# A change to a kernel

A Trainium2 kernel in raw Bass. Each change is traced through the code before it is run; then its result is given, and at the end why.

## The inputs

From the reference program:

~~~python
D_MODEL = 1024
BATCH = 1
SEQ = 512
DEPTH = 1
N_META = 16
BLOCK_Q = 128
A_HEADS = 8
A_HEAD_DIM = 64
A_WIDTH = A_HEADS * A_HEAD_DIM
IDX_HEADS = 8
IDX_DIM = 64
TOPK_MAX = 256
B_HEADS = 8
B_NOPE = 64
B_ROPE = 32
B_V = 64
B_WIDTH = B_HEADS * B_V
Q_LORA = 256
KV_LORA = 128
ROPE_THETA = 10000.0
REL_BUCKETS = 32
REL_MAX_DIST = 128
D_MIX = A_WIDTH + B_WIDTH
IN_SPLITS = (
    A_WIDTH,
    A_WIDTH,
    A_WIDTH,
    A_WIDTH,
    IDX_HEADS * IDX_DIM,
    IDX_DIM,
    IDX_HEADS,
    Q_LORA,
    KV_LORA,
    B_ROPE,
    B_WIDTH,
)
D_IN = sum(IN_SPLITS)
IN_OFFSETS = tuple(int(v) for v in np.cumsum(IN_SPLITS)[:-1])
ALPHA = (2.0 * DEPTH) ** 0.25
BETA = (8.0 * DEPTH) ** -0.25
LN_EPS = 1e-5
RMS_EPS = 1e-6
NEG = float(np.finfo(np.float32).min)
kernel_name = "hymba_dsa_mla_deepnorm"
_drawn_inputs = setup_inputs
def setup_inputs(seed: int = 0) -> dict:
    key = jax.random.key(seed)
    ks = jax.random.split(key, 16)
    f32 = jnp.float32
    nrm = lambda k, shape: jax.random.normal(k, shape, dtype=f32)
    return {
        "x": nrm(ks[0], (BATCH, SEQ, D_MODEL)),
        "meta_tokens": nrm(ks[1], (N_META, D_MODEL)),
        "ln_emb_g": 1.0 + 0.02 * nrm(ks[2], (D_MODEL,)),
        "ln_emb_b": 0.02 * nrm(ks[3], (D_MODEL,)),
        "w_in": nrm(ks[4], (DEPTH, D_MODEL, D_IN)) * D_MODEL ** -0.5,
        "w_uq": nrm(ks[5], (DEPTH, Q_LORA, B_HEADS * (B_NOPE + B_ROPE))) * Q_LORA ** -0.5,
        "q_norm_g": 1.0 + 0.02 * nrm(ks[6], (DEPTH, Q_LORA)),
        "w_ukv": nrm(ks[7], (DEPTH, KV_LORA, B_HEADS * (B_NOPE + B_V))) * KV_LORA ** -0.5,
        "kv_norm_g": 1.0 + 0.02 * nrm(ks[8], (DEPTH, KV_LORA)),
        "rel_bias": 0.2 * nrm(ks[9], (REL_BUCKETS, A_HEADS)),
        "w_out": nrm(ks[10], (DEPTH, D_MIX, D_MODEL)) * (D_MIX ** -0.5) * BETA,
        "ln_post_g": 1.0 + 0.02 * nrm(ks[11], (DEPTH, D_MODEL)),
        "ln_post_b": 0.02 * nrm(ks[12], (DEPTH, D_MODEL)),
    }
def setup_inputs(seed=0):
    import zlib
    import numpy as np
    out = dict(_drawn_inputs(seed))
    spreads = {}
    factors = {'ln_emb_g': 2.732,
     'ln_emb_b': 2.824,
     'q_norm_g': 8.0,
     'kv_norm_g': 8.0,
     'rel_bias': 8.0,
     'ln_post_g': 2.829,
     'ln_post_b': 2.887}
    for name, (base, spread) in spreads.items():
        noise = np.random.default_rng([zlib.crc32(name.encode()), seed]).standard_normal(out[name].shape)
        drawn = base * np.exp(spread * noise) if base else spread * noise
        out[name] = __import__('jax').numpy.asarray(drawn.astype(out[name].dtype))
    for name, factor in factors.items():
        out[name] = (out[name] * factor).astype(out[name].dtype)
    return out
~~~

## The kernel

This version passes the check below. Parts that the changes do not touch are left out, as marked.

~~~python
import math
from contextlib import ExitStack
import concourse.bass as bass
import concourse.mybir as mybir
import numpy as np
F32 = mybir.dt.float32
F32R = mybir.dt.float32r
BF16 = mybir.dt.bfloat16
ALU = mybir.AluOpType
ACT = mybir.ActivationFunctionType
AX_X = mybir.AxisListType.X
P = 128
D = 1024
DC = D // P
META = 16
NQ = 512
T = META + NQ
# ... lines 18 to 24 stand in the diff
ROPE = 32
QL = 256
KVL = 128
# ... lines 28 to 30 left out
BUCKETS = 32
# ... lines 32 to 34 left out
SCALE_A = HD ** -0.5
SCALE_B = (HD + ROPE) ** -0.5
# ... lines 37 to 40 left out
QA, KA, VA, GA, QI, KI, WI, CQ, CKV, KPE, GB = 0, 512, 1024, 1536, 2048, 2560, 2624, 2632, 2888, 3016, 3048
CHUNKS = [(128 * j, min(128, T - 128 * j)) for j in range(5)]
NK = [META + 128 * (i + 1) for i in range(QT)]
POFF = [0, 144, 416, 816]
PW = 1344
SOFF = [800, 0, 1024, 272]
UNITS = [[3, 1, 0], [2]]
CO = [0, 512, 912, 1184, 1328]
IOFF = [896, 1024, 512, 0]
IW = 1280
# ... lines 51 to 63 stand in the diff
SLOT, PREV = [], []
_pos, _owner = 0, {}
for _b in BLOCKS:
    if _b in WIDE and _pos % 2:
        _pos += 1
    if _b in EXTRA:
        SLOT.append(RING + EXTRA.index(_b))
        PREV.append(None)
        continue
    SLOT.append(_pos % RING)
# ... lines 74 to 83 stand in the diff
    order, loaded = [], [0]
    def need(block, extra=0):
        while loaded[0] < len(BLOCKS) and (loaded[0] <= NB[block] or extra):
            prev = PREV[loaded[0]]
            if (prev is not None and ("J",) + last_reader(prev) not in order
                    or BLOCKS[loaded[0]] in EXTRA and ("S", 2 * HEADS - 1) not in order):
                assert loaded[0] > NB[block], (block, BLOCKS[prev])
                break
            extra -= loaded[0] > NB[block]
# ... lines 93 to 122 stand in the diff
            job("qi", h // 2 + 2)
    for c in range(3, DC):
# ... lines 125 to 138 left out
    va = [(g, t) for g in range(2) for t in range(5)]
# ... lines 140 to 207 left out
    order.append(("LNC", QT - 1))
    return order
# ... lines 210 to 223 stand in the diff
LAST_JOB = [NJ[last_reader(_b)] for _b in range(len(BLOCKS))]
LAST_IN_JOB = max(n for n, j in enumerate(JOBS) if j[0] != "out")
TOPK_OPS = 2 * QT
def build(nc, x, meta, ln_emb_g, ln_emb_b, rel_bias, ln_post_g, ln_post_b, weights, gains, onehot, cos_t,
          sin_t, out):
    vec_dram = nc.dram_tensor("bias_vector", (HEADS, VECW), F32, kind="Internal").ap()
    bias_dram = nc.dram_tensor("bias_by_distance", (HEADS, P, VECW), F32, kind="Internal").ap()
    ctx = ExitStack()
    with ctx:
        def sb(name, shape, dt=F32, into=None):
            return (into or ctx).enter_context(nc.sbuf_tensor(name, shape, dt))
        def sem(name):
            return ctx.enter_context(nc.semaphore(name))
        res = sb("res", [P, QT, D])
        hh = sb("hh", [P, DC, T], F32R)
        hl = sb("hl", [P, DC, T], F32R)
        raw = sb("raw", [P, RAW, DC, P])
        wh = sb("wh", [P, DC, RING * P], F32R)
        wl = sb("wl", [P, DC, RING * P], F32R)
        pr = sb("pr", [P, 2, PW])
        pt = sb("pt", [P, 2, PW])
        mix = sb("mix", [P, DC, NQ])
# ... lines 246 to 249 left out
        ident = sb("ident", [P, P])
        identb = sb("identb", [P, P], BF16)
        causal = sb("causal", [P, 144], BF16)
        tmp = sb("tmp", [P, 2, NQ])
        wi = sb("wi", [P, QT, HEADS])
        top8 = sb("top8", [P, QT, 8])
        st = sb("st", [P, 5, 2, 6])
# ... lines 257 to 264 stand in the diff
        rden = sb("rden", [P, 2, 4])
        gain = sb("gain", [P, 2 * DC + 3])
        gcol, bcol = gain[:, 0:DC], gain[:, DC:2 * DC]
        qg, kvg = gain[:, 2 * DC:2 * DC + 2], gain[:, 2 * DC + 2:2 * DC + 3]
        rb = sb("rb", [BUCKETS, HEADS])
        wit = sb("wit", [HEADS, NQ])
        eps_ln = sb("eps_ln", [P, 1])
        eps_rms = sb("eps_rms", [P, 1])
        with ExitStack() as latent:
            k_b = sb("k_b", [96, 2, T], into=latent)
            q_b = sb("q_b", [96, 2, NQ], into=latent)
            cqh = sb("cqh", [P, 2, NQ], F32R, latent)
            cql = sb("cql", [P, 2, NQ], F32R, latent)
            ckh = sb("ckh", [P, T], F32R, latent)
            ckl = sb("ckl", [P, T], F32R, latent)
            qpe = sb("qpe", [P, 2, NQ], into=latent)
            cos_sb = sb("cos_sb", [P, T], into=latent)
            sin_sb = sb("sin_sb", [P, T], into=latent)
# ... lines 283 to 286 left out
        bias = sb("bias", [P, HEADS, T], into=sparse)
        ks = sb("ks", [P, 2, 2, T], F32R, sparse)
        pad = sb("pad", [P, 1152], into=sparse)
        with ExitStack() as index:
# ... lines 291 to 297 stand in the diff
        oh_sb = iw[0:BUCKETS, 0:VECW]
        vec_sb = mix[0:HEADS, 0:2, :].rearrange("p a n -> p (a n)")[:, 0:VECW]
        ps_s = ctx.enter_context(nc.psum_tensor("ps_s", [P, 1536], F32))
        ps_t = ctx.enter_context(nc.psum_tensor("ps_t", [P, 1024], F32))
        ps_o = ctx.enter_context(nc.psum_tensor("ps_o", [P, 512], F32))
        ps_j = ctx.enter_context(nc.psum_tensor("ps_j", [P, 2, 512], F32))
# ... lines 304 to 308 left out
        raw_in = [sem(f"raw_in{s}") for s in range(RAW)]
        vec_out = sem("vec_out")
# ... lines 311 to 314 left out
        y_out = sem("y_out")
        made = sem("made")
# ... lines 317 to 322 stand in the diff
        stats = sem("stats")
        root = sem("root")
        xn_done = sem("xn_done")
        x_t = sem("x_t")
        h_aff = sem("h_aff")
        h_high = sem("h_high")
        h_high_act = sem("h_high_act")
# ... lines 330 to 332 left out
        h_low = sem("h_low")
        meta_s = sem("meta_s")
        vec_mm = sem("vec_mm")
        vec_cp = sem("vec_cp")
        job_mm = sem("job_mm")
# ... lines 338 to 345 stand in the diff
        wi_cp = sem("wi_cp")
        i_mm = sem("i_mm")
# ... lines 348 to 363 left out
        ln_s = sem("ln_s")
        y_done = sem("y_done")
# ... lines 366 to 379 stand in the diff
        def ring_of(high, b):
            buf, slot = (wh if high else wl), SLOT[b]
            if slot >= RING:
                buf, slot = (wxh if high else wxl), slot - RING
            return cells(buf[:, :, slot * P:slot * P + P], b)
        def low_made(eng, b):
            eng.wait_ge(w_low, LOW_BY_DVE[:b + 1].count(False))
            if any(LOW_BY_DVE[:b + 1]):
                eng.wait_ge(w_low_dve, LOW_BY_DVE[:b + 1].count(True))
        def slot_free(eng, b):
            if PREV[b] is not None:
# ... lines 391 to 398 stand in the diff
        def high_part(act, b):
            act.wait_ge(raw_in[b % RAW], 16 * (b // RAW + 1))
            slot_free(act, b)
            act.activation(ring_of(True, b), raw_of(b), ACT.Copy).then_inc(w_high, 1)
# ... lines 403 to 409 left out
        def k_free(act, n):
            if n:
                act.wait_ge(s_mm, 2 * (HEADS + 2 * n))
            else:
# ... lines 414 to 420 stand in the diff
        def _(sp):
            sp.dma_start(x_meta, meta).then_inc(x_in[4], 16)
# ... lines 423 to 427 left out
            for b in range(len(BLOCKS)):
                if b >= RAW:
                    low_made(sp, b - RAW)
                sp.dma_start(raw_of(b), cells(weights[b], b)).then_inc(raw_in[b % RAW], 16)
# ... lines 432 to 440 stand in the diff
                    sp.dma_start(emb_b, ln_emb_b.partition_broadcast(P)).then_inc(emb_in, 16)
            sp.wait_ge(t_mm, 6 * HEADS)
# ... lines 443 to 450 left out
        def _(pool):
            pool.memset(ident[:, :], 0.0).then_inc(made, 1)
# ... lines 453 to 459 stand in the diff
            pool.affine_select(out=identb[:, :], in_=identb[:, :], compare_op=ALU.not_equal, fill=1.0, base=0,
                               pattern=[[-1, P]], channel_multiplier=1).then_inc(made, 1)
# ... lines 462 to 497 left out
        def _(act):
# ... lines 499 to 501 left out
            for n in range(6):
# ... lines 503 to 506 left out
                if n:
                    t, r = TILES[n - 1]
                    src = x_meta if t == 4 else res[:, t, :]
                    act.wait_ge(shift, 2 * n)
# ... lines 511 to 536 stand in the diff
                    j = NJ[kind, n, m]
                    bank = ps_j[:, j % 2, :]
# ... lines 539 to 553 stand in the diff
                            act.activation(qs[0:HD, n % 2, e, :], bank[HD * e:HD * e + HD, :], ACT.Copy,
                                           scale=SCALE_A).then_inc(job_act, 1)
# ... lines 556 to 561 stand in the diff
                        act.activation(v_b[0:r, m, :], bank[0:r, :], ACT.Copy).then_inc(job_act, 1)
                    elif kind == "qn":
# ... lines 564 to 588 left out
                elif stage == "BIAS":
                    act.wait_ge(rep_out, 16)
# ... lines 591 to 615 stand in the diff
                elif stage == "I":
                    h = arg[0]
                    if h == 2:
                        act.dma_start(bias_dram.rearrange("h p k -> p h k"),
                                      bass.AP(vec_dram.tensor, 0, [[0, P], [VECW, HEADS], [1, VECW]])).then_inc(rep_out, 16)
                    for u in range(3):
# ... lines 622 to 629 stand in the diff
                elif stage == "X":
# ... lines 631 to 676 left out
        def _(dve):
# ... lines 678 to 704 left out
            dve.tensor_tensor(mt, mt, bcol[:, :].unsqueeze(2).broadcast_to((P, DC, META)), ALU.add).then_inc(meta_s, 1)
            dve.wait_ge(meta_s, 2)
# ... lines 707 to 724 stand in the diff
                    j = NJ[kind, n, m]
# ... lines 726 to 743 stand in the diff
                                              ki[HD * v:HD * v + HD, v, s].bitcast(F32),
                                              ALU.subtract).then_inc(job_dve, 1)
# ... lines 746 to 777 left out
                    elif kind == "out":
# ... lines 779 to 781 left out
                        if n < 4:
                            dve.scalar_tensor_tensor(out=y, in0=y, scalar=ALPHA, in1=bank[:, 0:256], op0=ALU.mult,
                                                     op1=ALU.add).then_inc(job_dve, 1)
# ... lines 785 to 820 stand in the diff
                        dve.wait_ge(wi_cp, 1)
                        dve.wait_ge(made, 10)
# ... lines 823 to 913 left out
                elif stage == "LNB":
                    t = arg[0]
                    dve.wait_ge(job_dve, BY_DVE[NJ["out", 7, t] + 1])
# ... lines 917 to 923 stand in the diff
                                             in1=rstd[:, t:t + 1], op0=ALU.mult, op1=ALU.mult).then_inc(shift, 1)
# ... lines 925 to 933 left out
        def _(pe):
            pe.wait_ge(made, 2)
            pe.wait_ge(xn_done, 1)
            for c in range(DC):
                last = pe.transpose(ps_t[:, c * META:(c + 1) * META], x_meta[:, c * P:(c + 1) * P],
                                    ident[0:META, 0:META])
            last.then_inc(x_t, 1)
# ... lines 941 to 948 stand in the diff
                    pe.wait_ge(h_aff, c - 3)
                for t in range(QT):
                    last = pe.transpose(hbank(c)[:, t * P:(t + 1) * P], res[:, t, c * P:(c + 1) * P], ident[:, :])
                last.then_inc(x_t, 1)
            pe.wait_ge(made, 10)
            pe.wait_ge(meta_s, 4)
            def passes(dst, weights, states, rows, flip=False, ready=None, part=(True, True)):
                (wa, wb), (ha, hb) = weights, states
                n, count = 0, 3 * len(rows)
                for r in rows:
                    if ready:
                        ready(r)
                    for w, h in ((wa, ha), (wa, hb), (wb, ha)):
                        a, b = (h(r), w(r)) if flip else (w(r), h(r))
                        last = pe.matmul(dst, a, b, start=n == 0 and part[0], stop=n == count - 1 and part[1])
                        n += 1
                return last
            def both(high, low_, f):
                return (lambda r: f(high, r)), (lambda r: f(low_, r))
            def output_part(n, m, start, end):
# ... lines 969 to 976 left out
                return passes(dst, both(high, low_, lambda x, i: x[:, 2 * i:2 * i + 2, s:s + P]),
                              both(hh, hl, lambda x, i: x[:, base + i, m * P:m * P + P]), range(start, end),
                              flip=True, ready=ready if n in (0, 4, 5) and m == 0 else None, part=(start == 0, end == 4))
            for stage, *arg in ORDER:
# ... lines 981 to 987 stand in the diff
                    output_part(n, 0, 0, 3)
                elif stage == "J":
                    kind, n, m = arg
                    j = NJ[kind, n, m]
# ... lines 992 to 1019 stand in the diff
                        if kind == "qpe" and n == 0 and m == 0:
                            pe.wait_ge(low_act, 2)
# ... lines 1022 to 1028 left out
                    elif kind == "uv":
                        t0, r = CHUNKS[m]
                        if m == 0:
                            pe.wait_ge(low_act, 3)
                            pe.wait_ge(low_dve, 3)
                        last = passes(bank[0:r, :].rearrange("p (a n) -> p a n", a=4),
# ... lines 1035 to 1054 stand in the diff
                    last.then_inc(wi_mm, 1)
# ... lines 1056 to 1066 stand in the diff
                        pe.wait_ge(job_dve, BY_DVE[n])
                    for u, tiles in enumerate([[3], [2, 0], [1]]):
# ... lines 1069 to 1077 left out
                elif stage == "S":
# ... lines 1079 to 1081 left out
                    if g < HEADS and e == 0:
                        n = NJ["kn", p, 1] + 1
                        pe.wait_ge(job_act, BY_ACT[n])
# ... lines 1085 to 1091 stand in the diff
                        pe.wait_ge(job_dve, BY_DVE[n])
                        if p == 0:
                            pe.wait_ge(masked, QT + 1)
                    for u, tiles in enumerate(UNITS):
# ... lines 1096 to 1118 left out
                        last.then_inc(s_mm, 1)
                elif stage == "TP":
# ... lines 1121 to 1130 stand in the diff
                    last.then_inc(t_mm, 1)
                    if g:
# ... lines 1133 to 1168 left out
def weight_blocks(w_in, w_uq, w_ukv, w_out):
    got = np.zeros((len(BLOCKS), P, DC, P), np.float32)
    win = w_in[0].reshape(DC, P, -1).transpose(1, 0, 2)
    wout = w_out[0].reshape(DC, P, -1).transpose(1, 0, 2)
    wuq = w_uq[0].reshape(2, P, HEADS, HD + ROPE).transpose(1, 0, 2, 3)
# ... lines 1174 to 1183 stand in the diff
                got[b, :, 2 * g:2 * g + 2] = pe.reshape(P, 2, P)
                got[b, :, 4 + 2 * g:6 + 2 * g] = pe[..., swap].reshape(P, 2, P)
        elif kind in ("uv", "uqk"):
            if kind == "uv":
                got[b, :, 0:4] = wukv[:, :, HD:].reshape(P, 4, P)
            for p, (block, row) in enumerate(UP):
# ... lines 1190 to 1197 stand in the diff
        else:
            first = {"cq": CQ + n * P, "ckv": CKV, "qi": QI + n * P, "va": VA + n * P, "qa": QA + n * P,
# ... lines 1200 to 1203 left out
    half = BUCKETS // 2
# ... lines 1205 to 1232 left out
~~~

## The check

Each version is built for the chip and then run in the instruction-level simulator with its race detector on. The run must end, and the outputs must be finite and agree with the reference within bounds. A version can fail by a data race, a semaphore race, a deadlock, NaN or inf, wrong values, a read of memory that it has not written, or a refusal by the build. The simulator fills memory that was never written with NaN and refuses most reads of bytes that still belong to an earlier tile. The race detector takes semaphore waits and drains, with what follows from them, as order. Queue order serves between TensorE's matmuls and transposes, except in the row-tile case below; on another engine it does not order a compute instruction's write after an earlier compute instruction's read, whatever the distance. It also counts as data races, when nothing orders them, two engines on one PSUM bank and 32-partition quadrant, reads included; two matmuls from different row tiles of one tiling mode into one bank and quadrant; and two Pool instructions in which different Q7 cores both read or both write the same 16 partitions, the cores being counted from each operand's start partition. A wait on an engine's compute instruction covers its earlier compute instructions. Most reads of SBUF or PSUM bytes last written under another tensor's name are refused, padding included.

## Change 1, to the kernel above

~~~diff
--- before.py
+++ after.py
@@ -18,7 +18,6 @@
 QT = NQ // P
 TILES = [(4, META), (0, P), (1, P), (2, P), (3, P)]
 CUT = (512, 512, 512, 320)
-HIGH_BY_DVE = (2, 4, 6)
 HEADS = 8
 HD = 64
 PAIRS = HEADS // 2
@@ -51,13 +50,13 @@
 VECW = 656
 RING = 4
 RAW = 3
-BLOCKS = ([("cq", 0), ("cq", 1), ("ckv", 0), ("kpe", 0), ("ki", 0)] + [("qi", p) for p in range(PAIRS)]
+BLOCKS = ([("cq", 0), ("cq", 1), ("ckv", 0), ("kk", 0)] + [("qi", p) for p in range(PAIRS)]
           + [("gate", c) for c in range(DC)] + [("uqpe", 0), ("uv", 0), ("uqk", 1)])
 BLOCKS += [("va", 0), ("va", 1), ("va", 2), ("va", 3), ("uqk", 3)]
 for _p in range(PAIRS):
     BLOCKS += [("qa", _p), ("ka", _p)]
 BLOCKS += [("out", g) for g in range(8)]
-WIDE = {("cq", 0), ("ckv", 0), ("va", 0), ("va", 2)}
+WIDE = {("va", 0), ("va", 2)}
 EXTRA = [("out", 4), ("out", 5)]
 NB = {b: n for n, b in enumerate(BLOCKS)}
 UP = [(("uv", 0), 4), (("uqk", 1), 0), (("uqk", 1), 3), (("uqk", 3), 0)]
@@ -74,10 +73,11 @@
     PREV.append(_owner.get(_pos % RING))
     _owner[_pos % RING] = len(SLOT) - 1
     _pos += 1
-LOW_BY_DVE = [b in (("out", 0), ("out", 2), ("out", 4)) for b in BLOCKS]
+LOW_BY_DVE = [b in (("cq", 1), ("out", 0), ("out", 2), ("out", 4)) for b in BLOCKS]
+HIGH_BY_DVE = [b in (("cq", 0), ("cq", 1)) for b in BLOCKS]
 def last_reader(b):
     kind, n = BLOCKS[b]
-    return {"cq": ("cq", 0, 4), "ckv": ("ckv", 0, 4), "kpe": ("ckv", 0, 4), "ki": ("ki", 0, 1),
+    return {"ckv": ("ckv", 0, 1), "kk": ("kk", 0, 1),
             "uqpe": ("qpe", 1, 1), "uv": ("kn", 0, 1), "uqk": ("kn", 2 if n == 1 else 3, 1), "va": ("va", n // 2, 4),
             "ka": ("ka", n, 1), "out": ("out", n, 3)}.get(kind, (kind, n, 0))
 def schedule():
@@ -93,30 +93,32 @@
             order.append(("W", loaded[0]))
             loaded[0] += 1
     def job(kind, n=0, m=0, extra=1):
-        block = {"cq": ("cq", 1), "ckv": ("kpe", 0), "ki": ("ki", 0), "qpe": ("uqpe", 0), "uv": ("uv", 0),
+        block = {"cq": ("cq", 1), "ckv": ("ckv", 0), "kk": ("kk", 0), "qpe": ("uqpe", 0), "uv": ("uv", 0),
                  "qn": UP[n % PAIRS][0], "kn": UP[n % PAIRS][0], "va": ("va", 2 * n + 1)}.get(kind, (kind, n))
         need(block)
         order.append(("J", kind, n, m))
         need(block, extra)
-    for t in range(5):
-        job("cq", 0, t)
-    for t in range(5):
-        job("ckv", 0, t)
-        if t in (1, 4):
-            order.append(("RES", t // 4))
-    order.append(("RMS",))
-    job("ki", 0, 0)
-    job("ki", 0, 1)
+    job("cq", 0)
+    job("cq", 1)
+    order.append(("VEC",))
+    for m in range(2):
+        job("ckv", 0, m)
+    for m in range(2):
+        job("kk", 0, m)
+    order.append(("SS", 0))
     job("qi", 0)
+    order.append(("SS", 1))
+    order.append(("RES", 0))
+    job("qi", 1)
+    order.append(("RES", 1))
+    job("gate", 0)
     order.append(("RES", 2))
-    job("qi", 1)
-    order.append(("RES", 3))
-    order.append(("LOW", 0))
-    job("gate", 0)
-    order.append(("LOW", 1))
+    order.append(("WI",))
     rounds = list(range(ROUNDS))
     for h in range(HEADS):
         order.append(("I", h))
+        if h == 1:
+            order.append(("RES", 3))
         if h in (2, 4):
             job("gate", h // 2)
         if h in (1, 3):
@@ -210,14 +212,14 @@
 ORDER = schedule()
 JOBS = [s[1:] for s in ORDER if s[0] == "J"]
 NJ = {j: n for n, j in enumerate(JOBS)}
-EMPTY = {"cq": (1, 0), "ckv": (1, 0), "ki": (2, 2), "qi": (2, 2), "gate": (1, 0), "qpe": (0, 1), "uv": (1, 0),
+EMPTY = {"cq": (1, 1), "ckv": (1, 1), "kk": (4, 2), "qi": (2, 2), "gate": (1, 0), "qpe": (0, 1), "uv": (1, 0),
          "qn": (1, 1), "kn": (1, 1), "va": (1, 0), "qa": (2, 2), "ka": (4, 4), "out": (0, 1)}
 BY_ACT, BY_DVE = [0], [0]
 for _j in JOBS:
     BY_ACT.append(BY_ACT[-1] + EMPTY[_j[0]][0])
     BY_DVE.append(BY_DVE[-1] + EMPTY[_j[0]][1])
-BLOCK_OF = {"cq": lambda n, m: [("cq", 0), ("cq", 1)], "ckv": lambda n, m: [("ckv", 0), ("kpe", 0)],
-            "ki": lambda n, m: [("ki", 0)], "qpe": lambda n, m: [("uqpe", 0)], "uv": lambda n, m: [("uv", 0)],
+BLOCK_OF = {"cq": lambda n, m: [("cq", 0), ("cq", 1)], "ckv": lambda n, m: [("ckv", 0)],
+            "kk": lambda n, m: [("kk", 0)], "qpe": lambda n, m: [("uqpe", 0)], "uv": lambda n, m: [("uv", 0)],
             "qn": lambda n, m: [UP[n][0]], "kn": lambda n, m: [UP[n][0]],
             "va": lambda n, m: [("va", 2 * n), ("va", 2 * n + 1)]}
 MIXED = [s[1] for s in ORDER if s[0] == "MIX"]
@@ -257,8 +259,7 @@
         mv = sb("mv", [P, 5, 2])
         rstd = sb("rstd", [P, 5])
         nmr = sb("nmr", [P, 5])
-        sq = sb("sq", [P, 2, 5])
-        rq = sb("rq", [P, 2, 5])
+        ones = sb("ones", [P, P])
         mx = sb("mx", [P, 2, 4])
         nm = sb("nm", [P, 2, 4])
         den = sb("den", [P, 2, 4])
@@ -291,7 +292,10 @@
             ki = sb("ki", [P, 2, T], F32R, index)
             ci = sb("ci", [P, NQ], into=index)
         v_a = sb("v_a", [P, 5, HEADS * HD])
-        low = pr[:, :, :].rearrange("p b n -> p (b n)")[:, 0:5 * 456].rearrange("p (t n) -> p t n", t=5)
+        latent_t = mix[:, 2:DC, :].rearrange("p a n -> p (a n)")
+        cq_t, ckv_t = latent_t[:, 0:2 * NQ].rearrange("p (c n) -> p c n", c=2), latent_t[:, 2 * NQ:2 * NQ + T]
+        rq, rkv = latent_t[:, 2 * NQ + T:3 * NQ + T], latent_t[:, 3 * NQ + T:3 * NQ + 2 * T]
+        cq_sq, ckv_sq = pr[:, 0, 0:2 * NQ].rearrange("p (c n) -> p c n", c=2), pr[:, 1, 0:T]
         x_meta = pt[0:META, 1, 0:D]
         emb_g, emb_b = pt[:, 0, 0:D], pt[:, 1, 0:D]
         post_g, post_b = pr[:, 0, 0:D], pr[:, 1, 0:D]
@@ -317,6 +321,7 @@
         w_low = sem("w_low")
         w_low_dve = sem("w_low_dve")
         w_high = sem("w_high")
+        w_high_dve = sem("w_high_dve")
         scaled = sem("scaled")
         res_done = sem("res_done")
         zeroed = sem("zeroed")
@@ -338,8 +343,9 @@
         job_act = sem("job_act")
         job_dve = sem("job_dve")
         rope_t = sem("rope_t")
-        ssq = sem("ssq")
-        low_t = sem("low_t")
+        ss_mm = sem("ss_mm")
+        rms_r = sem("rms_r")
+        normed = sem("normed")
         low_act = sem("low_act")
         low_dve = sem("low_dve")
         wi_mm = sem("wi_mm")
@@ -366,14 +372,15 @@
         bn_s = sem("bn_s")
         eps = sem("eps")
         kp = sem("kp")
+        kp_swap = sem("kp_swap")
         def hbank(c):
-            return (ps_s[:, 512:1024], ps_o[:, :], ps_t[:, 512:1024], ps_j[:, 1, :])[c % 4]
-        def lbank(k):
-            return (ps_s if k % 2 == 0 else ps_t)[:, 0:T]
+            return (ps_s[:, 512:1024], ps_o[:, :], ps_t[:, 512:1024], ps_s[:, 1024:1536])[c % 4]
+        def vec_bank(n):
+            return (ps_s[0:HEADS, 0:512], ps_t[0:HEADS, P:P + VECW - 512])[n]
         def cells(buf, b):
             kind = BLOCKS[b][0]
             rows = {"uv": 7, "uqk": 6 if BLOCKS[b][1] == 1 else 3}.get(kind, DC)
-            cols = {"kpe": 72, "ki": HD}.get(kind, P)
+            cols = {"kk": HD + ROPE + HEADS}.get(kind, P)
             return buf[:, 0:rows, 0:cols]
         def raw_of(b):
             return cells(raw[:, b % RAW, :, :], b)
@@ -391,8 +398,13 @@
                 eng.wait_ge(job_mm, LAST_JOB[PREV[b]] + 1)
             if SLOT[b] >= RING:
                 eng.wait_ge(s_neg, 4 * HEADS)
+        def high_made(eng, b):
+            if HIGH_BY_DVE[b]:
+                eng.wait_ge(w_high_dve, HIGH_BY_DVE[:b + 1].count(True))
+            else:
+                eng.wait_ge(w_high, HIGH_BY_DVE[:b + 1].count(False))
         def low_part(eng, b, done):
-            eng.wait_ge(w_high, b + 1)
+            high_made(eng, b)
             slot_free(eng, b)
             eng.tensor_tensor(ring_of(False, b), raw_of(b), ring_of(True, b).bitcast(F32),
                               ALU.subtract).then_inc(done, 1)
@@ -414,7 +426,8 @@
                 act.wait_ge(s_mm, 2 * HEADS)
                 act.wait_ge(job_mm, NJ["kn", PAIRS - 1, 1] + 1)
                 act.wait_ge(rope_t, 2)
-                act.wait_ge(low_dve, 5)
+                act.wait_ge(low_dve, 3)
+                act.wait_ge(kp, 4)
                 act.wait_ge(qpe_in, 32 * PAIRS)
         block = ctx.enter_context(nc.Block())
         @block.sync
@@ -432,9 +445,6 @@
                 if b == 3:
                     sp.dma_start(cos_sb[:, :], cos_t).then_inc(tab_in, 16)
                     sp.dma_start(sin_sb[:, :], sin_t).then_inc(tab_in, 16)
-                if b == 5:
-                    sp.wait_ge(vec_cp, 2)
-                    sp.dma_start(vec_dram, vec_sb).then_inc(vec_out, 16)
                 if b == 4:
                     sp.wait_ge(x_t, DC + 1)
                     sp.dma_start(emb_g, ln_emb_g.partition_broadcast(P)).then_inc(emb_in, 16)
@@ -453,7 +463,7 @@
             pool.wait_ge(made, 1)
             pool.affine_select(out=ident[:, :], in_=ident[:, :], compare_op=ALU.not_equal, fill=1.0, base=0,
                                pattern=[[-1, P]], channel_multiplier=1).then_inc(made, 1)
-            for buf, value in ((identb[:, :], 0.0), (causal[:, :], 0.0), (ci[:, :], 0.0), (sq[:, :, :], 1.0),
+            for buf, value in ((identb[:, :], 0.0), (causal[:, :], 0.0), (ci[:, :], 0.0), (ones[:, :], 1.0),
                                (mask[:, :], 0.0)):
                 pool.memset(buf, value).then_inc(made, 1)
             pool.wait_ge(made, 7)
@@ -511,26 +521,15 @@
                     act.activation(src[0:r, :], src[0:r, :], ACT.Identity, bias=nmr[0:r, t:t + 1],
                                    scale=rstd[0:r, t:t + 1]).then_inc(xn_done, 1)
             act.wait_ge(par_in, 32)
-            high_part(act, 0)
             for c in range(DC):
                 act.wait_ge(x_t, c + 2)
-                if c >= 2:
-                    act.wait_ge(h_low, c - 1)
-                act.activation(tmp[:, c % 2, :], hbank(c), ACT.Identity, bias=bcol[:, c:c + 1],
-                               scale=gcol[:, c:c + 1]).then_inc(h_aff, 1)
-                if c not in HIGH_BY_DVE:
-                    act.wait_ge(h_aff, c + 1)
-                    act.activation(hh[:, c, META:T], tmp[:, c % 2, :], ACT.Copy).then_inc(h_high_act, 1)
-                if c == 2:
-                    high_part(act, 1)
-            for n in range(2):
-                act.wait_ge(vec_mm, n + 1)
-                w = (512, VECW - 512)[n]
-                act.activation(vec_sb[:, 512 * n:512 * n + w], ps_s[0:HEADS, 1024 * n:1024 * n + w],
-                               ACT.Copy).then_inc(vec_cp, 1)
+                act.activation(hh[:, c, META:T], hbank(c), ACT.Identity, bias=bcol[:, c:c + 1],
+                               scale=gcol[:, c:c + 1]).then_inc(h_high, 1)
+                if c == 4:
+                    high_part(act, 2)
             for stage, *arg in ORDER:
                 if stage == "W":
-                    if arg[0] >= 2:
+                    if arg[0] >= 3:
                         high_part(act, arg[0])
                 elif stage == "J":
                     kind, n, m = arg
@@ -539,15 +538,23 @@
                     if EMPTY[kind][0]:
                         act.wait_ge(job_mm, j + 1)
                     if kind == "cq":
-                        r = CHUNKS[m][1]
-                        act.activation(low[0:r, m, 0:QL], bank[0:r, 0:QL], ACT.Copy).then_inc(job_act, 1)
+                        act.activation(cq_t[:, n, :], bank, ACT.Copy).then_inc(job_act, 1)
                     elif kind == "ckv":
-                        r = CHUNKS[m][1]
-                        act.activation(low[0:r, m, QL:QL + 200], bank[0:r, 0:200], ACT.Copy).then_inc(job_act, 1)
-                    elif kind == "ki":
+                        act.activation(ckv_t[:, 264 * m:264 * m + 264], bank[:, 0:264], ACT.Copy).then_inc(job_act, 1)
+                    elif kind == "kk":
                         for v in range(2):
                             act.activation(ki[HD * v:HD * v + HD, v, 264 * m:264 * m + 264], bank[0:HD, 0:264],
                                            ACT.Copy).then_inc(job_act, 1)
+                        act.activation(k_b[HD:HD + ROPE, 1, 264 * m:264 * m + 264], bank[HD:HD + ROPE, 0:264],
+                                       ACT.Copy).then_inc(job_act, 1)
+                        a, b = (META, 0) if m == 0 else (0, 264 - META)
+                        act.activation(wit[:, b:b + 264 - a], bank[HD + ROPE:HD + ROPE + HEADS, a:264],
+                                       ACT.Copy).then_inc(job_act, 1)
+                        if m:
+                            half = ROPE // 2
+                            act.wait_ge(job_act, BY_ACT[j + 1])
+                            act.dma_start(k_b[HD:HD + half, 0, :], k_b[HD + half:HD + ROPE, 1, :]).then_inc(kp_swap, 16)
+                            act.dma_start(k_b[HD + half:HD + ROPE, 0, :], k_b[HD:HD + half, 1, :]).then_inc(kp_swap, 16)
                     elif kind in ("qi", "qa"):
                         q_free(act, kind, n)
                         for e in range(2):
@@ -556,6 +563,8 @@
                     elif kind == "gate":
                         if n == 0:
                             act.wait_ge(vec_out, 16)
+                        if n == 2:
+                            act.wait_ge(low_dve, 3)
                         act.activation(mix[:, n, :], bank, ACT.Silu).then_inc(job_act, 1)
                     elif kind == "uv":
                         r = CHUNKS[m][1]
@@ -591,25 +600,31 @@
                     act.wait_ge(s_mm, 2 * HEADS)
                     act.wait_ge(job_mm, NJ["kn", PAIRS - 1, 1] + 1)
                     act.wait_ge(rope_t, 2)
-                    act.wait_ge(low_dve, 5)
+                    act.wait_ge(low_dve, 3)
+                    act.wait_ge(kp, 4)
                     act.wait_ge(qpe_in, 32 * PAIRS)
                     spread_bias(0)
-                elif stage == "RMS":
-                    act.wait_ge(ssq, 10)
-                    for k, n in enumerate((QL, KVL)):
-                        act.activation(rq[:, k, :], sq[:, k, :], ACT.Sqrt, bias=eps_rms[:, 0:1],
-                                       scale=1.0 / n).then_inc(root, 1)
-                elif stage == "LOW":
-                    for c in range(2) if arg[0] == 0 else ():
-                        act.wait_ge(low_t, c + 1)
-                        act.activation(cqh[:, c, :], lbank(c)[:, META:T], ACT.Copy,
-                                       scale=qg[:, c:c + 1]).then_inc(low_act, 1)
-                    if arg[0] == 0:
-                        continue
-                    act.wait_ge(low_t, 3)
-                    act.activation(ckh[:, :], lbank(2), ACT.Copy, scale=kvg[:, 0:1]).then_inc(low_act, 1)
-                    act.wait_ge(low_t, 4)
-                    act.activation(wit[:, :], lbank(3)[64:72, META:T], ACT.Copy).then_inc(low_act, 1)
+                elif stage == "VEC":
+                    act.wait_ge(vec_mm, 2)
+                    for n in range(2):
+                        w = (512, VECW - 512)[n]
+                        act.activation(vec_sb[:, 512 * n:512 * n + w], vec_bank(n), ACT.Copy).then_inc(vec_cp, 1)
+                    act.wait_ge(vec_cp, 2)
+                    act.dma_start(vec_dram, vec_sb).then_inc(vec_out, 16)
+                elif stage == "SS" and arg[0] == 0:
+                    act.wait_ge(ss_mm, 1)
+                    act.activation(rq, ps_s[:, 0:NQ], ACT.Sqrt, bias=eps_rms[:, 0:1], scale=1.0 / QL).then_inc(root, 1)
+                    for c in range(2):
+                        act.wait_ge(normed, c + 1)
+                        act.activation(cqh[:, c, :], cq_t[:, c, :], ACT.Copy).then_inc(low_act, 1)
+                elif stage == "SS":
+                    act.wait_ge(ss_mm, 2)
+                    for m in range(2):
+                        act.activation(rkv[:, 264 * m:264 * m + 264], ps_s[:, 512 + 512 * m:776 + 512 * m], ACT.Sqrt,
+                                       bias=eps_rms[:, 0:1], scale=1.0 / KVL).then_inc(root, 1)
+                    act.wait_ge(normed, 3)
+                    act.activation(ckh[:, :], ckv_t, ACT.Copy).then_inc(low_act, 1)
+                elif stage == "WI":
                     act.wait_ge(wi_mm, 1)
                     act.activation(wi[:, :, :], ps_o[:, 0:QT * HEADS].rearrange("p (t h) -> p t h", t=QT),
                                    ACT.Copy, scale=SCALE_W).then_inc(wi_cp, 1)
@@ -622,8 +637,6 @@
                         act.wait_ge(i_mm, 3 * h + u + 1)
                         if h >= 2:
                             act.wait_ge(i_add, 4 * (h - 1))
-                        elif h == 0 and u == 0:
-                            act.wait_ge(low_t, 4)
                         w = (512, 512, 256)[u]
                         act.activation(pr[:, h % 2, 512 * u:512 * u + w], ps_s[:, 512 * u:512 * u + w],
                                        ACT.Relu).then_inc(i_relu, 1)
@@ -707,18 +720,22 @@
             dve.tensor_copy(hh[:, :, 0:META], mt).then_inc(meta_s, 1)
             dve.wait_ge(meta_s, 3)
             dve.tensor_tensor(hl[:, :, 0:META], mt, hh[:, :, 0:META].bitcast(F32), ALU.subtract).then_inc(meta_s, 1)
+            for n in range(2):
+                dve.wait_ge(raw_in[n], 16)
+                dve.tensor_copy(ring_of(True, n), raw_of(n)).then_inc(w_high_dve, 1)
+            low_part(dve, 1, w_low_dve)
             for c in range(DC):
-                if c in HIGH_BY_DVE:
-                    dve.wait_ge(h_aff, c + 1)
-                    dve.tensor_copy(hh[:, c, META:T], tmp[:, c % 2, :]).then_inc(h_high, 1)
-                    dve.wait_ge(h_high, len([d for d in HIGH_BY_DVE if d <= c]))
-                else:
-                    dve.wait_ge(h_high_act, c + 1 - len([d for d in HIGH_BY_DVE if d <= c]))
+                dve.wait_ge(h_high, c + 1)
+                if c >= 2:
+                    dve.wait_ge(h_low, c - 1)
+                dve.tensor_scalar(tmp[:, c % 2, :], hbank(c), gcol[:, c:c + 1], bcol[:, c:c + 1], ALU.mult,
+                                  ALU.add).then_inc(h_aff, 1)
+                dve.wait_ge(h_aff, c + 1)
                 dve.tensor_tensor(hl[:, c, META:T], tmp[:, c % 2, :], hh[:, c, META:T].bitcast(F32),
                                   ALU.subtract).then_inc(h_low, 1)
             for stage, *arg in ORDER:
                 if stage == "W":
-                    if LOW_BY_DVE[arg[0]]:
+                    if LOW_BY_DVE[arg[0]] and arg[0] > 1:
                         low_part(dve, arg[0], w_low_dve)
                 elif stage == "J":
                     kind, n, m = arg
@@ -726,18 +743,15 @@
                     bank = ps_j[:, j % 2, :]
                     if EMPTY[kind][1]:
                         dve.wait_ge(job_mm, j + 1)
-                    if kind in ("cq", "ckv"):
-                        r, k, w = CHUNKS[m][1], int(kind == "ckv"), (KVL if kind == "ckv" else QL)
-                        a = low[0:r, m, QL * k:QL * k + w]
+                    if kind == "cq":
                         dve.wait_ge(job_act, BY_ACT[j + 1])
-                        if kind == "cq" and m == 0:
-                            dve.wait_ge(made, 6)
-                        if k or m:
-                            dve.wait_ge(ssq, 5 * k + m)
-                        dve.tensor_tensor_reduce(tmp[0:r, 1, 0:w], a, a, 1.0, 0.0, ALU.mult, ALU.add,
-                                                 sq[0:r, k, m:m + 1]).then_inc(ssq, 1)
-                    elif kind == "ki":
+                        dve.tensor_tensor(cq_sq[:, n, :], bank, cq_t[:, n, :], ALU.mult).then_inc(job_dve, 1)
+                    elif kind == "ckv":
+                        s = slice(264 * m, 264 * m + 264)
                         dve.wait_ge(job_act, BY_ACT[j + 1])
+                        dve.tensor_tensor(ckv_sq[:, s], bank[:, 0:264], ckv_t[:, s], ALU.mult).then_inc(job_dve, 1)
+                    elif kind == "kk":
+                        dve.wait_ge(job_act, BY_ACT[j] + 2)
                         s = slice(264 * m, 264 * m + 264)
                         for v in range(2):
                             dve.tensor_tensor(ki[HD - HD * v:P - HD * v, v, s], bank[0:HD, 0:264],
@@ -785,36 +799,34 @@
                         else:
                             dve.wait_ge(job_dve, BY_DVE[NJ["out", n - 4, m] + 1])
                             dve.tensor_tensor(y, y, bank[:, 0:256], ALU.add).then_inc(job_dve, 1)
-                elif stage == "RMS":
-                    dve.wait_ge(root, 7)
-                    dve.reciprocal(rq[:, :, :], rq[:, :, :]).then_inc(ssq, 1)
-                    dve.wait_ge(ssq, 11)
-                    for t, (_, r) in enumerate(CHUNKS):
-                        for k, (a, b) in enumerate([(0, QL), (QL, QL + KVL)]):
-                            dve.tensor_scalar(low[0:r, t, a:b], low[0:r, t, a:b], rq[0:r, k, t:t + 1], None,
-                                              ALU.mult).then_inc(ssq, 1)
-                elif stage == "LOW":
-                    for c in range(2) if arg[0] == 0 else ():
+                elif stage == "SS" and arg[0] == 0:
+                    dve.wait_ge(root, 6)
+                    dve.reciprocal(rq, rq).then_inc(rms_r, 1)
+                    dve.wait_ge(rms_r, 1)
+                    for c in range(2):
+                        dve.scalar_tensor_tensor(out=cq_t[:, c, :], in0=cq_t[:, c, :], scalar=qg[:, c:c + 1], in1=rq,
+                                                 op0=ALU.mult, op1=ALU.mult).then_inc(normed, 1)
+                    for c in range(2):
                         dve.wait_ge(low_act, c + 1)
-                        dve.scalar_tensor_tensor(out=cql[:, c, :], in0=lbank(c)[:, META:T], scalar=qg[:, c:c + 1],
-                                                 in1=cqh[:, c, :].bitcast(F32), op0=ALU.mult,
-                                                 op1=ALU.subtract).then_inc(low_dve, 1)
-                    if arg[0] == 0:
-                        continue
+                        dve.tensor_tensor(cql[:, c, :], cq_t[:, c, :], cqh[:, c, :].bitcast(F32),
+                                          ALU.subtract).then_inc(low_dve, 1)
+                elif stage == "SS":
+                    dve.wait_ge(root, 8)
+                    dve.reciprocal(rkv, rkv).then_inc(rms_r, 1)
+                    dve.wait_ge(rms_r, 2)
+                    dve.scalar_tensor_tensor(out=ckv_t, in0=ckv_t, scalar=kvg[:, 0:1], in1=rkv, op0=ALU.mult,
+                                             op1=ALU.mult).then_inc(normed, 1)
                     dve.wait_ge(low_act, 3)
-                    dve.scalar_tensor_tensor(out=ckl[:, :], in0=lbank(2), scalar=kvg[:, 0:1],
-                                             in1=ckh[:, :].bitcast(F32), op0=ALU.mult,
-                                             op1=ALU.subtract).then_inc(low_dve, 1)
-                    dve.wait_ge(low_act, 4)
+                    dve.tensor_tensor(ckl[:, :], ckv_t, ckh[:, :].bitcast(F32), ALU.subtract).then_inc(low_dve, 1)
+                    k0, k1 = k_b[HD:HD + ROPE, 0, :], k_b[HD:HD + ROPE, 1, :]
+                    dve.wait_ge(kp_swap, 32)
                     dve.wait_ge(tab_in, 32)
-                    dve.tensor_tensor(k_b[64:96, 0, :], lbank(3)[0:32, :], cos_sb[0:32, :], ALU.mult).then_inc(kp, 1)
-                    dve.tensor_tensor(k_b[64:96, 1, :], lbank(3)[32:64, :], sin_sb[32:64, :],
-                                      ALU.mult).then_inc(low_dve, 1)
-                    dve.wait_ge(kp, 1)
-                    dve.wait_ge(low_dve, 4)
-                    dve.tensor_tensor(k_b[64:96, 0, :], k_b[64:96, 0, :], k_b[64:96, 1, :], ALU.add).then_inc(kp, 1)
+                    dve.tensor_tensor(k1, k1, cos_sb[HD:HD + ROPE, :], ALU.mult).then_inc(kp, 1)
+                    dve.tensor_tensor(k0, k0, sin_sb[HD:HD + ROPE, :], ALU.mult).then_inc(kp, 1)
                     dve.wait_ge(kp, 2)
-                    dve.tensor_copy(k_b[64:96, 1, :], k_b[64:96, 0, :]).then_inc(low_dve, 1)
+                    dve.tensor_tensor(k0, k0, k1, ALU.add).then_inc(kp, 1)
+                    dve.wait_ge(kp, 3)
+                    dve.tensor_copy(k1, k0).then_inc(kp, 1)
                 elif stage == "I":
                     h = arg[0]
                     if h == 0:
@@ -917,7 +929,7 @@
                     dve.bn_stats(st[:, t, 1, :], res[:, t, 512:1024]).then_inc(bn_s, 1)
                     dve.wait_ge(bn_s, 10 + 2 * t + 2)
                     dve.bn_aggr(mv[:, t, :], st[:, t, :, :].rearrange("p a b -> p (a b)")).then_inc(stats, 1)
-                    dve.wait_ge(root, 7 + t + 1)
+                    dve.wait_ge(root, 8 + t + 1)
                     dve.reciprocal(rstd[:, t:t + 1], rstd[:, t:t + 1]).then_inc(shift, 1)
                     dve.wait_ge(shift, 10 + 2 * t + 1)
                     dve.scalar_tensor_tensor(out=nmr[:, t:t + 1], in0=mv[:, t, 0:1], scalar=-1.0,
@@ -941,8 +953,9 @@
             pe.wait_ge(oh_in, 16)
             pe.wait_ge(par_in, 32)
             for n, (a, b) in enumerate([(0, 512), (512, VECW)]):
-                pe.matmul(ps_s[0:HEADS, 1024 * n:1024 * n + b - a], rb[:, :], oh_sb[:, a:b], start=True,
-                          stop=True).then_inc(vec_mm, 1)
+                if n:
+                    pe.wait_ge(meta_s, 1)
+                pe.matmul(vec_bank(n), rb[:, :], oh_sb[:, a:b], start=True, stop=True).then_inc(vec_mm, 1)
             pe.wait_ge(xn_done, 5)
             for c in range(DC):
                 if c >= 4:
@@ -981,7 +994,7 @@
                 if stage == "EARLY":
                     n = 4 + arg[0]
                     j = NJ["out", n, 0]
-                    pe.wait_ge(w_high, NB["out", n] + 1)
+                    high_made(pe, NB["out", n])
                     low_made(pe, NB["out", n])
                     pe.wait_ge(job_act, BY_ACT[j - 1])
                     pe.wait_ge(job_dve, BY_DVE[j - 1])
@@ -992,28 +1005,40 @@
                     bank = ps_j[:, j % 2, :]
                     b = max(NB[x] for x in BLOCK_OF.get(kind, lambda n, m, k=kind: [(k, n)])(n, m))
                     first = min(NB[x] for x in BLOCK_OF.get(kind, lambda n, m, k=kind: [(k, n)])(n, m))
-                    pe.wait_ge(w_high, b + 1)
+                    if kind == "cq":
+                        if n == 0:
+                            high_made(pe, b)
+                            low_made(pe, b)
+                            for c in range(DC):
+                                pe.wait_ge(h_low, c + 1)
+                                for k in range(2):
+                                    last = passes(ps_j[:, k, :], both(wh, wl, lambda x, c: x[:, c, k * P:k * P + P]),
+                                                  both(hh, hl, lambda x, c: x[:, c, META:T]), [c],
+                                                  part=(c == 0, c == DC - 1))
+                                    if c == DC - 1:
+                                        last.then_inc(job_mm, 1)
+                        continue
+                    high_made(pe, b)
                     low_made(pe, b)
                     if j >= 2:
                         pe.wait_ge(job_act, BY_ACT[j - 1])
                         if BY_DVE[j - 1]:
                             pe.wait_ge(job_dve, BY_DVE[j - 1])
                     s = SLOT[first] * P
-                    if kind in ("cq", "ckv", "va", "out"):
-                        w = {"cq": QL, "ckv": 200, "va": 256, "out": 256}[kind]
+                    if kind in ("va", "out"):
+                        w = 256
                         if kind == "out":
                             early = n in (4, 5) and m == 0
                             last = output_part(n, m, 3 if early else 0, 4)
                         else:
                             t0, r = CHUNKS[m]
                             last = passes(bank[0:r, 0:w], both(wh, wl, lambda x, c: x[:, c, s:s + w]),
-                                          both(hh, hl, lambda x, c: x[:, c, t0:t0 + r]), range(DC), flip=True,
-                                          ready=(lambda c: pe.wait_ge(h_low, c + 1)) if j == 0 else None)
+                                          both(hh, hl, lambda x, c: x[:, c, t0:t0 + r]), range(DC), flip=True)
                     elif kind in ("qi", "qa", "gate"):
                         last = passes(bank, both(wh, wl, lambda x, c: x[:, c, s:s + P]),
                                       both(hh, hl, lambda x, c: x[:, c, META:T]), range(DC))
-                    elif kind in ("ki", "ka"):
-                        r = HD if kind == "ki" else P
+                    elif kind in ("ckv", "kk", "ka"):
+                        r = HD + ROPE + HEADS if kind == "kk" else P
                         last = passes(bank[0:r, 0:264], both(wh, wl, lambda x, c: x[:, c, s:s + r]),
                                       both(hh, hl, lambda x, c: x[:, c, 264 * m:264 * m + 264]), range(DC))
                     elif kind in ("qpe", "qn"):
@@ -1035,20 +1060,21 @@
                                       both(wh, wl, lambda x, c: x[:, 0:4, s:s + P]),
                                       both(ckh, ckl, lambda x, c: x[:, t0:t0 + r]), range(1), flip=True)
                     last.then_inc(job_mm, 1)
-                elif stage == "LOW":
-                    pe.wait_ge(ssq, 21)
-                    pe.wait_ge(vec_cp, 2)
-                    for k in (2 * arg[0], 2 * arg[0] + 1):
-                        a, b = [(0, P), (P, QL), (QL, QL + KVL), (QL + KVL, 456)][k]
-                        if k >= 2:
-                            pe.wait_ge(low_act, k - 1)
-                            pe.wait_ge(low_dve, k - 1)
-                        for t, (t0, r) in enumerate(CHUNKS):
-                            last = pe.transpose(lbank(k)[0:b - a, t0:t0 + r], low[0:r, t, a:b], ident[0:r, 0:r])
-                        last.then_inc(low_t, 1)
+                elif stage == "SS":
+                    pe.wait_ge(made, 6)
                     if arg[0] == 0:
-                        continue
-                    pe.wait_ge(low_act, 4)
+                        pe.wait_ge(vec_cp, 2)
+                        pe.wait_ge(job_dve, BY_DVE[NJ["cq", 1, 0] + 1])
+                        for c in range(2):
+                            last = pe.matmul(ps_s[:, 0:NQ], ones[:, :], cq_sq[:, c, :], start=c == 0, stop=c == 1)
+                    else:
+                        pe.wait_ge(job_dve, BY_DVE[NJ["ckv", 0, 1] + 1])
+                        for m in range(2):
+                            last = pe.matmul(ps_s[:, 512 + 512 * m:776 + 512 * m], ones[:, :],
+                                             ckv_sq[:, 264 * m:264 * m + 264], start=True, stop=True)
+                    last.then_inc(ss_mm, 1)
+                elif stage == "WI":
+                    pe.wait_ge(job_act, BY_ACT[NJ["kk", 0, 1] + 1])
                     for t in range(QT):
                         last = pe.transpose(ps_o[:, HEADS * t:HEADS * t + HEADS], wit[:, t * P:(t + 1) * P],
                                             ident[0:HEADS, 0:HEADS])
@@ -1056,11 +1082,10 @@
                 elif stage == "I":
                     h = arg[0]
                     if h == 0:
-                        n = NJ["ki", 0, 1] + 1
+                        n = NJ["kk", 0, 1] + 1
                         pe.wait_ge(job_act, BY_ACT[n])
                         pe.wait_ge(job_dve, BY_DVE[n])
-                        pe.wait_ge(low_act, 3)
-                        pe.wait_ge(low_dve, 3)
+                        pe.wait_ge(root, 8)
                     if h % 2 == 0:
                         n = NJ["qi", h // 2, 0] + 1
                         pe.wait_ge(job_act, BY_ACT[n])
@@ -1085,7 +1110,7 @@
                         pe.wait_ge(job_dve, BY_DVE[n])
                         pe.wait_ge(qpe_in, 32 * (p + 1))
                         if p == 0:
-                            pe.wait_ge(low_dve, 5)
+                            pe.wait_ge(kp, 4)
                     if g >= HEADS and e == 0:
                         n = max(NJ["ka", p, 1], NJ["qa", p, 0]) + 1
                         pe.wait_ge(job_act, BY_ACT[n])
@@ -1121,10 +1146,7 @@
                     g = arg[0]
                     src = pr[:, g % 2, :]
                     pe.wait_ge(scaled, 4 * g + 4)
-                    if g == 0:
-                        pe.wait_ge(low_act, 4)
-                        pe.wait_ge(low_dve, 4)
-                    else:
+                    if g:
                         pe.wait_ge(t_act, 2 * g)
                     for i in range(QT):
                         last = pe.transpose(ps_t[:, i * P:(i + 1) * P], src[:, POFF[i]:POFF[i] + P], ident[:, :])
@@ -1174,10 +1196,10 @@
     wukv = w_ukv[0].reshape(P, HEADS, 2 * HD)
     swap = [*range(ROPE // 2, ROPE), *range(ROPE // 2)]
     for b, (kind, n) in enumerate(BLOCKS):
-        if kind == "kpe":
-            got[b, :, :, 0:32] = win[:, :, KPE:KPE + 32]
-            got[b, :, :, 32:64] = win[:, :, [KPE + k for k in swap]]
-            got[b, :, :, 64:72] = win[:, :, WI:WI + HEADS]
+        if kind == "kk":
+            got[b, :, :, 0:HD] = win[:, :, KI:KI + HD]
+            got[b, :, :, HD:HD + ROPE] = win[:, :, KPE:KPE + ROPE]
+            got[b, :, :, HD + ROPE:HD + ROPE + HEADS] = win[:, :, WI:WI + HEADS]
         elif kind == "uqpe":
             for g in range(2):
                 pe = wuq[:, :, 4 * g:4 * g + 4, HD:]
@@ -1190,8 +1212,6 @@
                 if block == (kind, n):
                     got[b, :, row:row + 2] = wuq[:, :, 2 * p:2 * p + 2, 0:HD].reshape(P, 2, P)
                     got[b, :, row + 2] = wukv[:, 2 * p:2 * p + 2, 0:HD].reshape(P, P)
-        elif kind == "ki":
-            got[b, :, :, 0:HD] = win[:, :, KI:KI + HD]
         elif kind == "out":
             c, col = (4 if n < 4 else 0), 256 * (n % 4)
             got[b] = wout[:, c:c + 4, col:col + 256].reshape(P, DC, P)
~~~

### Trace

1. Hunks in order:
 - `HIGH_BY_DVE` becomes a per-block list. `kpe` and `ki` merge into `kk`, `WIDE` keeps only `va`, and `cq 1` is lowered on VectorE.
 - `last_reader`, `schedule`, `EMPTY` and `BLOCK_OF` follow; `RES 3` moves behind `I 1`.
 - `sq` and the old `rq` leave, `ones` enters, and latent views sit in `mix` and `pr`.
 - New semaphores are `w_high_dve`, `ss_mm`, `rms_r`, `normed` and `kp_swap`. `hbank(3)` moves to `ps_s` and `vec_bank` is new.
 - `high_made` is added. The vector DMA moves to ScalarE, and h high comes straight from PSUM.
 - The stages `VEC`, `SS` and `WI` replace `RMS` and `LOW`. Waits on `root`, `low_dve` and `kp` change, and so does the weight packing.

2. Does the ring still place blocks safely? Blocks 0 to 3 take slots 0 to 3, and qi 0 to 3 take slots 0 to 3 again. `uqk 1` is at position 18, so `va 0` skips 19 and takes 20, slot 0. The skipped slot 3 keeps gate 7 as owner, and `va 3` waits for it. The first job loads 0, 1, then 2; the second loads 3; ckv 0 loads 4, whose previous reader ("cq",0,0) is already in the order. kk 1 loads 7 after ("kk",0,1). Each load has its reader ahead of it.

3. High and low counts. VectorE makes high 0 and 1 (`w_high_dve` 1, 2). ScalarE makes block 2 at `c == 4`, giving `w_high` 1, and block 3 needs count 2. The loop skips `W` below 3, so none is doubled. `low_part(dve, 1, ...)` gives `w_low_dve` 1, matching the first True; later `W 1` is skipped by `arg[0] > 1`. SP at b=3 waits for low 0, which follows high 0, so raw slot 0 is free. The left-out Pool loop supplies low 0. ScalarE at c=4 waits for DMA 2 and, through `x_t` and `h_aff`, for VectorE's use of DMAs 0 and 1, all issued before that SP wait, so no cycle forms.

4. h tiles. For c=0 PE fills `ps_s[512:1024]`, ScalarE reads after `x_t` 2, and VectorE reads after `h_high` 1. PE at c=4 waits `h_aff` 1, which follows both reads of that bank; c=7 waits 4 for `ps_s[1024:1536]`. Can the two readers collide in one bank? ScalarE reaches c+4 only after PE refilled it, hence after VectorE read it. `tmp` at c=2 waits `h_low` 1. The affine is rounded slightly differently on the two engines, but `hl` is `tmp - hh`, so their sum keeps VectorE's value.

5. Vector banks. `vec_bank(1)` is `ps_t[0:8, 128:272]`, in the bank of the meta transposes. PE waits `meta_s` 1 first. The line that makes it is left out; the printed add is the second increment, working on `mt` in place. `vec_bank(0)` is `ps_s` bank 0, which no `hbank` touches. ScalarE copies both in `VEC`, waits `vec_cp` 2, then sends the DMA; gate 0 waits `vec_out` 16 before overwriting `mix[0]`. PE waits `vec_cp` 2 in `SS 0` before rewriting `ps_s`.

6. cq jobs. At n=0 PE interleaves k=0 and k=1 in two different banks, with start at c=0 and stop at c=7. Two open groups in different banks do not clear each other's bits, as the Trainium skill's PSUM page states. `job_mm` becomes 1 and 2; n=1 only continues. VectorE waits `job_act` 1, then squares with one PSUM input. ckv 0 is j=2 and waits `job_act` 1, `job_dve` 1. Balanced.

7. kk counts: ScalarE makes two ki copies, one k_b and one wit, so 4; VectorE makes 2. VectorE starts at `BY_ACT[j] + 2` while ScalarE's last two reads may run. Is this a bank conflict? VectorE reads partitions 0:64, ScalarE 64:96 and 96:104: quadrants 0 and 1 against 2 and 3. The PSUM page allows different quadrants of a bank at once. wit ranges: m=0 writes 0:248 from 16:264, m=1 writes 248:512 from 0:264. Complete.

8. Rope key. ScalarE waits `job_act` for the end of kk 1, then two DMAs fill `k_b[64:80,0]` and `k_b[80:96,0]` crosswise, which equals the old `swap`. VectorE waits `kp_swap` 32, the full sum of both, before altering plane 1. kp goes 1, 2, wait, 3, wait, 4. All operands start at partition 64. The table rows move from 0:32 and 32:64 to 64:96; the old code took cos and sin from different 32-row groups, which fits a table repeating every 32 rows, though its contents are not printed.

9. Latent views: flat `mix[2:8]` has 3072 elements. cq_t is 0:1024, ckv_t 1024:1552, rq 1552:2064, rkv 2064:2592; disjoint and inside. Gate 2, the first gate over this region, waits `low_dve` 3, after both cql and ckl; every other use is earlier in that chain. `cq_sq` is pr flat 0:1024 and `ckv_sq` 1344:1872, disjoint. ScalarE waits `ss_mm` 2 before its first `I` write to pr.

10. Norm order. PE waits `made` 6, which is the `ones` memset, and `job_dve` for the squares. Root starts at 5, then rq makes 6 and rkv's halves 7 and 8. VectorE's in-place write of cq_t after its own read is ordered through `job_dve`, `ss_mm`, `root`. cql waits `low_act`, which follows `normed`. The ckv path has the same chain with `root` 8. LNB now waits 8 + t + 1, matching. The broadcast of column sums by `ones` gives every partition the sum, with scales 1/QL and 1/KVL.

11. Do stages deadlock? PE `SS 0` needs only cq squares and `vec_cp`; ScalarE then makes root 6, VectorE makes normed, ScalarE low_act, VectorE low_dve. PE qi 0 needs only kk 0 drained. `SS 1` repeats this. PE at `I 0` waits `root` 8, so all sqrt reads of `ps_s` are over. `WI` waits wit via `job_act`; `ps_o`'s readers ended before `h_low` 8. No cycle.

12. Removed waits. TP's g=0 waits protected `ps_t` from latent readers; its only early reader now is `vec_cp`, already waited. `low_dve` 5 becomes 3 plus `kp` 4 on ScalarE and `kp` 4 alone on PE, covering k_b. `RES` bodies are left out, so its new place after `I 1` is not decided by printed lines. The tensors' own sizes grow by 512 - 80 = 432 bytes, small.

13. Forecast: no fault follows from the printed lines. The riskiest access is kk's simultaneous PSUM reading, closed by the quadrant split between `bank[0:HD]` and `bank[HD:...]`; the remaining doubt is the unprinted `RES` code and space total.

Verdict before the run: it passes the check (chance of passing: 82 in 100).

### Result

The version passed the check. It also gave the right result on a Trainium2 chip.

## Why change 1 passed

A near version failed with a data race:

~~~text
PsumBankConflict: PSUM bank conflict (core 0): DVE READ(ps_t) and the earlier PE WRITE(ps_t) both use PSUM bank 3, partitions 0-31, and nothing orders them: the earlier instruction is PE instruction #10 and engine DVE is only synchronized with PE instructions through #8.
Prior Instruction I-2422 :  PE Matmult out=[dt.float32@ps_t_set+128:[[1024, 8], [1, 144]]] in=[dt.float32@iw_set+512:[[1280, 32], [1, 144]], dt.float32@rb_set:[[8, 32], [1, 8]]] start_tensor_calc=True stop_tensor_calc=True tile_size=(32, 32) tile_position=(0, 0)  update:S[vec_mm]++1
[cut]
~~~

From that version to this one:

~~~diff
--- before.py
+++ after.py
@@ -726,5 +726,5 @@
             low_part(dve, 1, w_low_dve)
             for c in range(DC):
-                dve.wait_ge(x_t, c + 2)
+                dve.wait_ge(h_high, c + 1)
                 if c >= 2:
                     dve.wait_ge(h_low, c - 1)
@@ -732,5 +732,4 @@
                                   ALU.add).then_inc(h_aff, 1)
                 dve.wait_ge(h_aff, c + 1)
-                dve.wait_ge(h_high, c + 1)
                 dve.tensor_tensor(hl[:, c, META:T], tmp[:, c % 2, :], hh[:, c, META:T].bitcast(F32),
                                   ALU.subtract).then_inc(h_low, 1)
@@ -955,4 +954,6 @@
             pe.wait_ge(par_in, 32)
             for n, (a, b) in enumerate([(0, 512), (512, VECW)]):
+                if n:
+                    pe.wait_ge(meta_s, 1)
                 pe.matmul(vec_bank(n), rb[:, :], oh_sb[:, a:b], start=True, stop=True).then_inc(vec_mm, 1)
             pe.wait_ge(xn_done, 5)
@@ -960,5 +961,4 @@
                 if c >= 4:
                     pe.wait_ge(h_aff, c - 3)
-                    pe.wait_ge(h_high, c - 3)
                 for t in range(QT):
                     last = pe.transpose(hbank(c)[:, t * P:(t + 1) * P], res[:, t, c * P:(c + 1) * P], ident[:, :])
~~~

The easiest place to break is `vec_bank(1)`, `ps_t[0:HEADS, P:P + VECW - 512]`. The eight meta transposes fill columns 0 to 127 of `ps_t`, and this matmul writes columns 128 to 271 of the same bank on partitions 0 to 7.

VectorE still has to read the transposed meta tokens after `x_t`. PE's own queue says nothing about when that read ends, and disjoint columns do not help. The PSUM page of the Trainium skill says two engines may not use one bank and quadrant together, and the message applies the same rule.

The near version lacked `if n: pe.wait_ge(meta_s, 1)`. The diff also moves VectorE's `h_high` wait ahead of its read of `hbank(c)`, which orders that read after ScalarE's; the message does not report that pair, and its bank 3 holds no `hbank`. Its message names the write `ps_t_set+128`, 144 columns, updating `vec_mm`. It says VectorE is synchronized with PE only through #8, which matches the last of eight transposes; #10 is then the second vector matmul. The reader's instruction is cut off. It is likely the left-out first meta operation, since the printed add is followed by `dve.wait_ge(meta_s, 2)`.

In this version the wait holds PE until that read is over. Before the change the second vector matmul went to `ps_s`, away from the transposes. Of the other new sharings, kk's two readers are safe because VectorE takes rows 0 to 63 and ScalarE's overlapping reads take 64 to 103. The two readers of `hbank(c)` are ordered by `h_high`, and those of the cq and ckv banks by `job_act`.

The trace in hindsight. The pass was reached, and step 5 decided it: it placed `ps_t[0:8, 128:272]` in the meta transposes' bank and cited `meta_s` 1. It did not spell out VectorE's read as the hazard, and step 13 ranked kk's reads as riskiest instead.

Step 11, "needs only cq squares and `vec_cp`": PE also waits `made` 6. Step 11, "needs only kk 0 drained": qi 0 also waits `high_made` and `low_made` for its block.

Step 12, "its only early reader now is `vec_cp`": VectorE's meta read and both engines' reads of `hbank(2)` and `hbank(6)` also use `ps_t`; all are over earlier.

Steps 3, 5, 8 and 12 leaned on left-out lines. The pass settles, for the simulator, the `RES` placement and the space; the right result supports the repeated table rows.

To carry over. When a matmul output is moved into unused columns of a PSUM bank, list every engine still reading other columns of that bank and quadrant, and find the wait that holds the writer until they finish.
